# A change to a kernel

A Trainium2 kernel in raw Bass. Each change is traced through the code before it is run; then its result is given, and at the end why.

## The inputs

From the reference program:

~~~python
D_MODEL = 1024
BATCH = 1
SEQ = 512
DEPTH = 2
N_MIXERS = 2
N_NSA_LAYERS = (DEPTH + N_MIXERS - 1) // N_MIXERS
N_DIFF_LAYERS = DEPTH // N_MIXERS
REL_BUCKETS = 32
REL_MAX_DIST = 128
N_BIAS_MAPS = 16
NSA_HEADS = 16
NSA_GROUPS = 4
NSA_HPG = NSA_HEADS // NSA_GROUPS
NSA_HEAD_DIM = D_MODEL // NSA_HEADS
NSA_WIDTH = NSA_HEADS * NSA_HEAD_DIM
NSA_KV = NSA_GROUPS * NSA_HEAD_DIM
CMP_BLOCK = 32
CMP_STRIDE = 16
CMP_HIDDEN = 2 * NSA_HEAD_DIM
SEL_BLOCK = 64
SEL_TOPK = 8
WINDOW = 512
NSA_QBLOCK = 64
NSA_SPLIT_SIZES = [NSA_WIDTH] + [NSA_KV] * 6 + [3 * NSA_HEADS, NSA_WIDTH]
NSA_IN = sum(NSA_SPLIT_SIZES)
DIFF_HEADS = 8
DIFF_HALF = D_MODEL // (2 * DIFF_HEADS)
DIFF_VDIM = 2 * DIFF_HALF
DIFF_WIDTH = DIFF_HEADS * DIFF_VDIM
DIFF_IN = 4 * DIFF_WIDTH
DIFF_QBLOCK = 128
NEG = -1e30
BIG = 1e9
EPS = 1e-6
GRID_W = 64
NA_WIN_ROWS = 8
NA_WIN_COLS = 16
NA_HEADS = 16
NA_HEAD_DIM = D_MODEL // NA_HEADS
MLA_HEADS = 16
MLA_Q_RANK = 384
MLA_KV_RANK = 256
MLA_NOPE = 64
def setup_inputs(seed=0):
    out = dict(first_inputs(seed))
    for name, value in second_inputs(seed + 1).items():
        if name != "x":
            out[name + "_2"] = value
    return out
def setup_inputs(seed=0):
    import zlib
    import numpy as np
    out = dict(_drawn_inputs(seed))
    spreads = {}
    factors = {'diff_lambda_k1': 3.055,
     'diff_lambda_k2': 2.743,
     'norm_g_2': 6.584,
     'na_rpb_2': 8.0,
     'mla_q_norm_2': 8.0,
     'mla_kv_norm_2': 8.0,
     'ple_norm_2': 115.894}
    for name, (base, spread) in spreads.items():
        noise = np.random.default_rng([zlib.crc32(name.encode()), seed]).standard_normal(out[name].shape)
        drawn = base * np.exp(spread * noise) if base else spread * noise
        out[name] = __import__('jax').numpy.asarray(drawn.astype(out[name].dtype))
    for name, factor in factors.items():
        out[name] = (out[name] * factor).astype(out[name].dtype)
    return out
~~~

## The kernel

This version passes the check below. Parts that the changes do not touch are left out, as marked.

~~~python
from contextlib import ExitStack
import numpy as np
import concourse.bass as bass
from concourse import mybir
F32 = mybir.dt.float32
F32R = mybir.dt.float32r
ALU = mybir.AluOpType
ACT = mybir.ActivationFunctionType
AX = mybir.AxisListType.X
P = 128
D = 1024
T = 512
NT = T // P
KC = D // P
UNIT = 2048
EPS = 1e-6
BIG = 3.0e38
MASKED = -1e30
BUCKETS = 32
HEADS = 16
DIFF_HEADS = 8
LAMBDA_INIT = 0.8 - 0.6 * float(np.exp(-0.3))
SPAN = 1024
# ... lines 24 to 27 left out
Q_RANK, KV_RANK = 384, 256
ROPE = 32
PLE = 256
GATES = 3 * HEADS
RUNS = {}
N_UNITS = 0
# ... lines 34 to 40 stand in the diff
                      taken=sum(4 * r["parts"] for r in RUNS.values() if r["taker"] == taker),
                      others=sum(4 * r["parts"] for r in RUNS.values() if r["taker"] != taker))
    N_UNITS += blocks * len(nks)
# ... lines 44 to 51 stand in the diff
_run("diff_v", 2, (4, 4), 512, "tokens")
_run("diff_z", 2, (4, 4), 512, "features")
_run("diff_q", 2, (4, 4), 512, "features")
_run("diff_k", 2, (4, 4), 512, "features")
_run("diff_out", 2, (4, 4), 512, "tokens")
_run("na_v", 2, (4, 4), 512, "tokens")
_run("na_z", 2, (4, 4), 512, "features")
_run("na_q", 2, (4, 4), 512, "features")
_run("na_k", 2, (4, 4), 512, "features")
_run("na_out", 2, (4, 4), 512, "tokens")
_run("ple0_proj", 1, (2,), 1024, "tokens", parts=2)
_run("ple0_gate", 2, (4, 4), 512, "tokens")
# ... lines 64 to 74 left out
def _program(nc, A, out):
    with ExitStack() as ctx:
        def sb(name, cols, dt=F32):
            return ctx.enter_context(nc.sbuf_tensor(name, [P, cols], dt))
        def sem(name):
            return ctx.enter_context(nc.semaphore(name))
# ... lines 81 to 95 left out
        gate = sb("gate", NT * 48)
        subln = sb("subln", DIFF_HEADS)
        SLOTS = 3
        SLOT, BEFORE, NTH = list(range(SLOTS)), [None] * SLOTS, [0] * SLOTS
# ... lines 100 to 108 left out
        w_hi = [ring("w_hi", b, 0, UNIT, F32R) for b in range(SLOTS)]
        w_lo = [ring("w_lo", b, 1, UNIT, F32R) for b in range(SLOTS)]
# ... lines 111 to 120 left out
        split = nc.alloc_sbuf_tensor_at("split", [P, 6 * KC * T], F32R, offset=ARENA_AT)
        x_scratch = nc.dram_tensor("x_scratch", (T, D), F32, kind="Internal").ap()
        psum = ctx.enter_context(nc.psum_tensor("psum", [P, 8, 512], F32))
        def bank(n, width=512):
            return psum[:, n, 0:width]
# ... lines 126 to 130 left out
        w_high, w_ready = sem("w_high"), sem("w_ready")
        w_used = sem("w_used")
        bank_done = sem("bank_done")
        bank_free = {"act": sem("bank_free_act"), "dve": sem("bank_free_dve")}
# ... lines 135 to 144 left out
        split_hi = sem("split_hi")
        x_spilled, x_back = sem("x_spilled"), sem("x_back")
        block = ctx.enter_context(nc.Block())
        LAG = 3
        QH, QL, KH, KL, VH, VL = (n * KC * T for n in range(6))
        class Flow:
            def __init__(self, name, steps, branches, last=None):
# ... lines 152 to 155 left out
                self.scored, self.taken, self.exp = sem(f"{name}_scored"), sem(f"{name}_taken"), sem(f"{name}_exp")
# ... lines 157 to 230 left out
        def _(sp):
            def unit(n):
                sp.dma_start(w_raw[SLOT[n]][:], A["weights"][n]).then_inc(w_loaded[SLOT[n]], 16)
            for t in range(NT):
                sp.dma_start(x[:, t * D:(t + 1) * D], A["x"][t * P:(t + 1) * P]).then_inc(x_in[t], 16)
# ... lines 236 to 239 left out
            for n in range(SLOTS, N_UNITS):
                used, count = consumed(BEFORE[n])
                sp.wait_ge(used, count)
                for f in (nsa_flow, diff_flow, na_flow, mla_flow):
                    if n == RUNS[f.name + "_out"]["unit"] + 2:
                        sp.wait_ge(f.turned, f.steps * (1 if f is diff_flow else 2))
# ... lines 246 to 248 left out
            for t in range(NT):
                sp.wait_ge(chain_normed, final_chain.n + t + 1)
                sp.dma_start(out[t * P:(t + 1) * P, :], at(final_chain.xn + t * D, D)).then_inc(out_written, 16)
# ... lines 252 to 254 left out
        def split_high(act, n, part=0, parts=1):
            b = SLOT[n]
            act.wait_ge(w_loaded[b], 16 * (NTH[n] + 1))
            c = piece(part, parts)
            high = nc.scalar.activation(w_hi[b][:, c], w_raw[b][:, c], ACT.Copy)
            if part + 1 == parts:
                high.then_inc(w_high, 1)
        def split_low(pool, n, part=None, parts=4):
# ... lines 263 to 265 left out
            low = nc.gpsimd.tensor_tensor(w_lo[b][:, c], w_raw[b][:, c], w_hi[b][:, c].bitcast(F32), ALU.subtract)
            if part in (None, parts - 1):
                low.then_inc(w_ready, 1)
        def next_unit(run, i, a):
            return run["unit"] + len(run["nks"]) * (i if run["parts"] == run["blocks"] else 0) + a + 2
        def wait_bank(pe, run, i, j):
            other = "dve" if run["taker"] == "act" else "act"
            pe.wait_ge(bank_free[run["taker"]], run["taken"] + 4 * i + j + 1)
            pe.wait_ge(bank_free[other], run["others"] + j + 1)
# ... lines 275 to 277 left out
        def products(pe, run, i, a, j, banks=4, gated_by=None, between=None, base=0):
            w, nk, u = run["width"], run["nks"][a], len(run["nks"])
            wide = run["parts"] > run["blocks"]
            k0, first = run["k0"] + sum(run["nks"][:a]), 512 * i if wide else 0
            b = SLOT[run["unit"] + a + (0 if wide else u * i)]
            for k in range(nk):
                if between is not None and k == nk // 2:
                    between()
                if gated_by is not None and j == 0:
                    pe.wait_ge(gated_by.gated, gated_by.groups_until(k0 + k))
                for wl, ul in ((0, 1), (1, 0), (0, 0)):
# ... lines 289 to 291 left out
                    if gated_by is not None:
                        uu, at_u = split, at_u + (QL if ul else QH)
                    if wide:
                        uu, at_u = split, WIDE_FROM[run["name"]][ul] + k * T
                    c = k * w + first
                    if run["mode"] == "features":
                        rows = min(w, P)
                        lhs, rhs = ww[:, c + j * P:c + j * P + rows], uu[:, at_u:at_u + T]
                        dst = psum[0:rows, base + j, :]
                    else:
                        lhs, rhs = uu[:, at_u + j * P:at_u + (j + 1) * P], ww[:, c:c + min(w, 512)]
                        dst = bank(j, min(w, 512))
# ... lines 304 to 310 stand in the diff
                for a in range(1 if begun else 0, u):
# ... lines 312 to 320 stand in the diff
                        mm.then_inc(w_used, 1)
        def begin_last(pe, f):
            run = RUNS[f.last]
            pe.wait_ge(w_ready, run["unit"] + 3)
            for j in range(NT):
                mm = products(pe, run, 1, 0, j, base=4)
            mm.then_inc(w_used, 1)
        def last_keys(pe, f, j):
            run = RUNS[f.last]
            pe.wait_ge(w_ready, run["unit"] + 4)
            products(pe, run, 1, 1, j, base=4).then_inc(bank_done, 1)
        def last_taken(f, j):
            return 4 + RUNS[f.last]["taken"] + 4 + j + 1
        def last_keys_high(act, f, j):
            act.wait_ge(bank_done, 4 * (RUNS[f.last]["block"] + 1) + j + 1)
            at_ = KH + (4 + j) * T
            nc.scalar.activation(split[:, at_:at_ + T], bank(4 + j), ACT.Copy).then_inc(split_hi, 1)
        def last_keys_low(dve, f, nth, j):
            dve.wait_ge(split_hi, 4 * (nth + 1) + j + 1)
            hi_, lo_ = KH + (4 + j) * T, KL + (4 + j) * T
            nc.vector.tensor_tensor(split[:, lo_:lo_ + T], bank(4 + j), split[:, hi_:hi_ + T].bitcast(F32), ALU.subtract)\
                .then_inc(bank_free["dve"], 1)
        def project_pool(pool, name, ends=False):
            run = RUNS[name]
            for i in range(run["blocks"]):
# ... lines 346 to 352 stand in the diff
                for a in range(len(run["nks"])):
                    if a + 1 == len(run["nks"]) and take:
                        for j in range(banks):
                            act.wait_ge(bank_done, 4 * (run["block"] + i) + (j + 1 if banks == 4 else 4))
                            if halves:
# ... lines 358 to 364 stand in the diff
            split_next(act, name, 1, 0)
            for j in range(NT):
                if j == 2:
                    compress_turn_scalar(act)
                    split_next(act, name, 1, 1)
                act.wait_ge(bank_done, 4 * (run["block"] + 1) + j + 1)
                take(1, j).then_inc(bank_free["act"], 1)
        def project_vector(dve, name, take, banks=4, halves=False, only=None):
            run = RUNS[name]
            for i in only or range(run["parts"]):
                for j in range(banks):
                    dve.wait_ge(bank_done, 4 * (run["block"] + i) + (j + 1 if banks == 4 else 4))
                    take(i, j).then_inc(bank_free["dve"], 4 // banks if banks != 2 else 1 + 2 * j)
# ... lines 378 to 385 left out
        def split_features_act(high, scale=1.0):
            def take(i, j):
                at_ = high + j * T + i * 4 * T
                return nc.scalar.activation(split[:, at_:at_ + T], bank(j), ACT.Copy, scale=scale)
            return take
        def split_features_dve(name, nth, high, low, scale=1.0):
            def take(i, j):
                nc.vector.wait_ge(split_hi, 4 * (nth + i) + j + 1)
                hi_, lo_ = high + j * T + i * 4 * T, low + j * T + i * 4 * T
                return nc.vector.scalar_tensor_tensor(out=split[:, lo_:lo_ + T], in0=bank(j), scalar=scale,
                                                      in1=split[:, hi_:hi_ + T].bitcast(F32), op0=ALU.mult, op1=ALU.subtract)
            return take
# ... lines 398 to 402 left out
        def split_tokens_dve(nth, high, low):
            def take(i, j):
                nc.vector.wait_ge(split_hi, 4 * (nth + i) + j + 1)
# ... lines 406 to 421 left out
        def split_heads_dve(nth, place):
            def take(i, j):
                nc.vector.wait_ge(split_hi, 4 * (nth + i) + j + 1)
# ... lines 425 to 434 left out
        def near_query_dve(nth):
            def take(i, j):
                nc.vector.wait_ge(split_hi, 4 * (nth + i) + j + 1)
# ... lines 438 to 459 left out
        def load_gain(act, k):
            act.dma_start(gain[k % 2][:], bass.AP(A["gains"].tensor, k * D, [[0, P], [1, D]])).then_inc(gain_in[k % 2], 16)
# ... lines 462 to 483 left out
        def project_turning(pe, c, name, order):
            run = RUNS[name]
            for a, j, turning in order:
                pe.wait_ge(w_ready, run["unit"] + a + 1)
# ... lines 488 to 490 left out
                mm = products(pe, run, 0, a, j, between=None if turning is None else lambda: turn_tile(pe, c, turning))
                if a == 0 and j == 3:
                    mm.then_inc(w_used, 1)
                if a == 1:
                    mm.then_inc(bank_done, 1)
        def square_y(act, c, name, i, j):
            act.wait_ge(bank_done, 4 * (RUNS[name]["block"] + i) + j + 1)
            nc.scalar.activation(at(c.xn + j * D + i * 512, 512), bank(j), ACT.Square, scale=1 / 32,
                                 accum_out=stat_col(Y_LATE if i else Y_EARLY, j)).then_inc(chain_y_square, 1)
        def square_x(act, c, t):
            if c is first_chain:
                act.wait_ge(x_in[t], 16)
            elif c in ple_chains:
                act.wait_ge(bank_free["dve"], 4 + RUNS[("na_out", "mla_out")[ple_chains.index(c)]]["taken"] + 4 + t + 1)
            elif c.post is None:
                act.wait_ge(e_used, 8 * (c is final_chain) + 4 + 4 + t + 1)
# ... lines 507 to 515 left out
        def split_next(act, name, i, a):
            split_high(act, next_unit(RUNS[name], i, a))
# ... lines 518 to 570 left out
        def take_y(dve, c, i, j):
            dve.wait_ge(chain_y_square, c.y + 4 * i + j + 1)
            nc.vector.tensor_tensor(at(Y + j * D + i * 512), bank(j), gain[c.post % 2][:, i * 512:(i + 1) * 512], ALU.mult)\
                .then_inc(bank_free["dve"], 1)
        def add_y(dve, c, name, t):
            run = RUNS[name]
            dve.wait_ge(bank_free["dve"], 4 + run["taken"] + 4 + t + 1)
            dve.wait_ge(chain_y_rstd, c.n - NT + t + 1)
            nc.vector.scalar_tensor_tensor(out=x_tile(t, 0, D), in0=at(Y + t * D, D), scalar=stat_col(Y_RSTD, t),
                                           in1=x_tile(t, 0, D), op0=ALU.mult, op1=ALU.add).then_inc(chain_summed, 1)
# ... lines 581 to 611 left out
        def begin(eng, f):
            run = RUNS[f.name + "_out"]
            eng.wait_ge(bank_free["dve"], 4 + run["taken"] - (4 if f.last else 0))
            eng.wait_ge(bank_free["act"], 4 + run["others"])
        def score_bank(i, m, n):
            return bank(2 * (i % 2) + m, n)
        def exps(act, f, i):
# ... lines 619 to 621 left out
            for m in range(2):
                act.wait_ge(f.taken, 2 * i + m + 1)
                nc.scalar.activation(p_map(f, i, m, n), p_map(f, i, m, n), ACT.Exp, scale=-1.0, bias=stat_of(neg_max, i, m),
                                     accum_out=stat_of(row_sum, i, m)).then_inc(f.exp, 1)
        def first_output(pe, f, j):
            run = RUNS[f.name + "_out"]
            pe.wait_ge(w_ready, run["unit"] + 1)
            pe.wait_ge(f.taken, 2 * (f.steps - 2 + j // 2) + j % 2 + 1)
            mm = products(pe, run, 0, 0, j, gated_by=f)
            if j == 3:
                mm.then_inc(w_used, 1)
        def load_strips(act, f, u):
            if u >= 2:
                act.wait_ge(f.taken, 2 * 4 * f.branches * (u - 1))
# ... lines 636 to 655 left out
        def diff_tensor(pe, f):
            def scores(i):
                u, _, qt, _ = f.list[i]
                n = keys(f, i)
                if i >= 2:
                    pe.wait_ge(f.taken, 2 * i - 2)
                for nth, (a, b) in enumerate(((QL, KH), (QH, KL), (QH, KH))):
                    for m in range(2):
                        lhs = split[64 * m:64 * m + 64, a + u * T + qt * P:a + u * T + qt * P + P]
                        rhs = split[64 * m:64 * m + 64, b + u * T:b + u * T + n]
                        mm = nc.tensor.matmul(score_bank(i, m, n), lhs, rhs, start=(nth == 0), stop=(nth == 2))
                        if nth == 2:
                            mm.then_inc(f.scored, 1)
            def turn(i):
                n = keys(f, i)
                pe.wait_ge(f.p, i + 1)
                if i < 2:
                    pe.wait_ge(bank_free["dve"], last_taken(f, i))
# ... lines 674 to 678 left out
            def values(d):
# ... lines 680 to 685 left out
                for r in range(2):
                    kts = f.list[2 * d + r][3]
                    for kt in kts:
                        pt = pt_cols(2 * d + r, 0, 0).start + kt * P
                        v = kt * D + u * P
                        for nth, (buf, a) in enumerate(((u_lo, VH), (u_hi, VL), (u_hi, VH))):
                            mm = nc.tensor.matmul(head_bank(d, r), buf[:, pt:pt + P], split[:, a + v:a + v + P],
# ... lines 693 to 842 left out
        N_PCT, N_VZ, N_CK, N_PC, N_REP, N_OUT = 16384, 18432, 20480, 20608, 20608, 22656
# ... lines 844 to 847 left out
        def sum_place(f, g, rows=slice(0, P)):
            c = T + (g % 2) * 2 * P
            return out_place(f)[rows, c:c + 2 * P]
        def score_products(f, i, m):
            u, qt, n = f.list[i][0], f.list[i][2], keys(f, i)
            rows = slice(64 * m, 64 * m + 64)
# ... lines 854 to 898 left out
        def pair_tensor(pe, f):
            B = f.branches
            def scores(i):
                if f is nsa_flow and i < 2:
                    pe.wait_ge(bank_free["act"], 4 + RUNS["nsa_out"]["others"] - 2 + 2 * i)
                if i >= 2:
                    pe.wait_ge(f.taken, 2 * i - 2)
                products = [score_products(f, i, m) for m in range(2)]
                for nth in range(3):
                    for m in range(2):
                        mm = nc.tensor.matmul(score_place(f, i, m), *products[m][nth], start=(nth == 0),
                                              stop=(nth == 2 and f is not mla_flow))
                        if nth == 2 and f is not mla_flow:
                            mm.then_inc(f.scored, 1)
            def rotary_scores(steps):
# ... lines 914 to 917 left out
                for nth in range(3):
                    for i, m, pairs in products:
                        mm = nc.tensor.matmul(score_place(f, i, m), *pairs[nth], start=False, stop=(nth == 2))
                        if nth == 2:
                            mm.then_inc(f.scored, 1)
            def turn(i):
# ... lines 924 to 926 left out
                for m in range(2):
# ... lines 928 to 930 left out
                    elif f.last:
                        pe.wait_ge(bank_free["dve"], last_taken(f, m))
# ... lines 933 to 935 left out
            def values(d, m):
# ... lines 937 to 941 left out
                if f.last and m == 0 and g < 2:
                    pe.wait_ge(bank_free["dve"], last_taken(f, 2 + g))
# ... lines 944 to 947 left out
                for kt in order:
                    a, b = (tiles.index(kt) if kt in tiles else None for tiles in (few, more))
                    dst = o.rearrange("p (r c) -> p r c", r=2) if kt in shared else o[:, P:2 * P] if a is None else o[:, 0:P]
                    for nth, buf in enumerate((u_lo, u_hi)):
                        mm = nc.tensor.matmul(dst, value_place(f, d, m, kt), pt_pair(buf, d, m, a, b),
# ... lines 953 to 955 left out
                if f is nsa_flow and br == 0:
                    j, kv = u % 4, 2 * (u // 4) + m
                    for place in (N_PC, N_PCT):
                        c = place + kv * T + 2 * h * P
                        mm = nc.tensor.matmul(o, split[:, N_VZ + (kv * 4 + j) * P:N_VZ + (kv * 4 + j + 1) * P],
                                              split[:, c:c + 2 * P], start=False, stop=False, skip_group_check=True)
                mm.then_inc(f.pv, 1)
# ... lines 963 to 986 left out
        def pair_vector(dve, f):
            B = f.branches
            def score(i):
# ... lines 990 to 994 left out
                for m in range(2):
                    dve.wait_ge(f.scored, 2 * i + m + 1)
                    nc.vector.tensor_tensor_reduce(
                        out=p_map(f, i, m, n), in0=score_bank(i, m, n), in1=bias_of(f, i, m), scale=-1.0,
                        scalar=BIG, op0=ALU.add, op1=ALU.min, accum_out=stat_of(neg_max, i, m)).then_inc(f.taken, 1)
# ... lines 1000 to 1034 left out
        def pair_scalar(act, f):
# ... lines 1036 to 1043 left out
            def low_out(g):
# ... lines 1045 to 1047 left out
                nc.scalar.activation(out_place(f)[64:P, 0:T], psum[64:P, 6 + g % 2, :], ACT.Copy).then_inc(f.low_out, 1)
# ... lines 1049 to 1127 left out
        def load_compress(act):
            act.dma_start(at(N_CONST, 256), A["compress"]).then_inc(cmp_in, 16)
# ... lines 1130 to 1163 left out
        def setup_vector(dve):
            dve.sem_inc(bank_free["dve"], 4)
            dve.sem_inc(bank_free["act"], 4)
            dve.sem_inc(e_used, 4)
# ... lines 1168 to 1177 left out
            done("dve", nc.vector.tensor_tensor(neg_lam[:, 0:1], neg_lam[:, 3:4], neg_lam[:, 2:3], ALU.subtract))
            settle("dve", dve)
            done("dve", nc.vector.tensor_scalar(neg_lam[:, 0:1], neg_lam[:, 0:1], -LAMBDA_INIT, None, ALU.add))
        cmp_sum, cmp_in = sem("cmp_sum"), sem("cmp_in")
        cmp_x, cmp_hi, cmp_lo = sem("cmp_x"), sem("cmp_hi"), sem("cmp_lo")
        cmp_kv, cmp_kv_taken, cmp_s = sem("cmp_kv"), sem("cmp_kv_taken"), sem("cmp_s")
        cmp_shifted, cmp_exp = sem("cmp_shifted"), sem("cmp_exp")
        cmp_ck, cmp_pct, cmp_pct_high, cmp_pct_taken = sem("cmp_ck"), sem("cmp_pct"), sem("cmp_pct_high"), sem("cmp_pct_taken")
        XQ, PART = 32 * 4 * CMP // 4, 4 * CMP
        def x_part(q, low):
            u = split[:, 8 * q * 2 * PART:8 * (q + 1) * 2 * PART]
            return u.rearrange("p (o b c) -> p o b c", o=8, b=2)[:, :, low, :]
        def x_quarter(q):
            return at(N_X + q * XQ, XQ).rearrange("p (o c) -> p o c", o=8)
        def hidden_of(side):
            return at(N_HID + side * PART, PART)
        def compress_blocks_vector(dve):
            dve.wait_ge(cmp_in, 32)
            dve.wait_ge(bank_free["dve"], 4 + RUNS["nsa_k"]["taken"] + 4)
# ... lines 1197 to 1203 left out
            act.wait_ge(cmp_x, 4)
            for q in range(4):
                nc.scalar.activation(x_part(q, 0), x_quarter(q), ACT.Copy).then_inc(cmp_hi, 1)
        def compress_low_vector(dve):
            for q in range(4):
# ... lines 1209 to 1236 stand in the diff
            for side in range(2):
                ins = nc.vector.tensor_tensor(hidden_of(side), bank(4 + side, PART), hidden_of(side), ALU.add)
            ins.then_inc(cmp_sum, 1)
        def compress_hidden_scalar(act):
            act.wait_ge(cmp_sum, 1)
            nc.scalar.activation(at(N_HID, 2 * PART), at(N_HID, 2 * PART), ACT.Silu).then_inc(cmp_x, 1)
        def compress_repeat_vector(dve):
            dve.wait_ge(cmp_x, 5)
            for g in range(4):
                q = 2 * (g % 2) + g // 2
                dst = at(N_REP + g * P, P).rearrange("p (j c) -> p j c", j=4)[:, :, 0:CMP]
                src = at(N_HID + PART + q * CMP, CMP).unsqueeze(1).to_broadcast([P, 4, CMP])
                nc.vector.tensor_copy(dst, src).then_inc(cmp_ck, 1)
        def compress_heads_tensor(pe):
            n = 4 * CMP
            pe.wait_ge(cmp_x, 5)
            nc.tensor.matmul(bank(6, n), w2_k, hidden_of(0), start=True, stop=True).then_inc(cmp_kv, 1)
            pe.wait_ge(cmp_ck, 4)
            for g in range(4):
                mm = nc.tensor.matmul(psum[:, 7, g * 64:(g + 1) * 64], at(N_REP + g * P, P), w2_v, start=True, stop=True)
            mm.then_inc(cmp_kv, 1)
# ... lines 1258 to 1273 left out
        def value_bank(j):
            return psum[32 * j:32 * j + 32, 7, 0:256].rearrange("p (k c) -> p k c", k=4)
# ... lines 1276 to 1281 left out
            for j in range(4):
                nc.vector.tensor_tensor(value_part(j, 1), value_bank(j), value_part(j, 0).bitcast(F32), ALU.subtract)\
                    .then_inc(cmp_kv_taken, 1)
        gates_done, gates_turned = sem("gates_done"), sem("gates_turned")
        def gates_of(eng_rows=GATES):
# ... lines 1287 to 1300 stand in the diff
            tr.then_inc(gates_turned, 1)
# ... lines 1302 to 1308 stand in the diff
                        rows = slice(64 * half, 64 * half + 64)
                        a, c = q + (4 * gp + j) * T + qt * P, N_CK + 64 * low + 32 * gp
                        o = (j * NT + qt) * 32
                        mm = nc.tensor.matmul(psum[:, 4 + 2 * gp + half, o:o + 32], split[rows, a:a + P],
                                              split[rows, c:c + 32], start=(nth == 0), stop=(nth == 2))
                        if j == 3 and qt == NT - 1 and nth == 2:
                            mm.then_inc(cmp_s, 1)
# ... lines 1316 to 1321 left out
        def compress_softmax_vector(dve):
# ... lines 1323 to 1343 left out
            dve.wait_ge(bank_free["act"], 4 + RUNS["nsa_gate"]["taken"] + 4)
# ... lines 1345 to 1369 left out
        def ple_tensor(pe, c, nth):
# ... lines 1371 to 1373 left out
            for i in range(2):
                pe.wait_ge(w_ready, run["unit"] + 1)
                for j in range(NT):
                    wait_bank(pe, run, i, j)
                    products(pe, run, i, 0, j).then_inc(bank_done, 1)
# ... lines 1379 to 1382 left out
        def residual_scalar(act, c, nth):
            name, proj = ("na_out", "mla_out")[nth], RUNS[f"ple{nth}_proj"]
# ... lines 1385 to 1389 left out
            def take_p(i, j):
                act.wait_ge(bank_done, 4 * (proj["block"] + i) + j + 1)
                nc.scalar.activation(at(PP + j * D + i * 512), bank(j), ACT.Copy).then_inc(bank_free["act"], 1)
# ... lines 1393 to 1409 left out
        def residual_vector(dve, c, nth):
            name = ("na_out", "mla_out")[nth]
            run = RUNS[name]
            def add_late(j):
                dve.wait_ge(bank_done, 4 * (run["block"] + 1) + j + 1)
                add_residual(1, j).then_inc(bank_free["dve"], 1)
# ... lines 1416 to 1449 left out
        def gate_scalar(act, c, nth):
            name = f"ple{nth}_gate"
            run = RUNS[name]
            def take(i, j):
                act.wait_ge(bank_done, 4 * (run["block"] + i) + j + 1)
                act.wait_ge(e_used, 8 * nth + 4 * i + j + 1)
                nc.scalar.activation(at(SIG + j * 512), bank(j), ACT.Sigmoid).then_inc(bank_free["act"], 1)
# ... lines 1457 to 1484 left out
        def gate_vector(dve, c, nth):
            run = RUNS[f"ple{nth}_gate"]
            def take(i, j):
                dve.wait_ge(bank_free["act"], 4 + run["taken"] + 4 * i + j + 1)
                nc.vector.tensor_tensor(at(SIG + j * 512), at(SIG + j * 512), at(PP + j * D + i * 512), ALU.mult).then_inc(e_mul, 1)
# ... lines 1490 to 1535 left out
        MLA_SCALE = (64 + ROPE) ** -0.5
# ... lines 1537 to 1543 left out
        def latent_squares(act):
            run = RUNS["mla_ckv"]
            for t in range(NT):
                act.wait_ge(bank_free["dve"], 4 + run["taken"] + t + 1)
# ... lines 1548 to 1593 left out
        def mla_rope_vector(dve):
# ... lines 1595 to 1601 left out
            dve.wait_ge(bank_free["dve"], 4 + run["taken"] + 4)
# ... lines 1603 to 1610 left out
        def mla_q_scalar(act):
            run = RUNS["mla_q"]
            for i in range(2):
                for j in range(NT):
                    act.wait_ge(bank_done, 4 * (run["block"] + i) + j + 1)
                    at_ = QH + j * T + i * 4 * T
                    nc.scalar.activation(split[:, at_:at_ + T], bank(j), ACT.Copy, scale=MLA_SCALE).then_inc(split_hi, 1)
# ... lines 1618 to 1622 left out
        def mla_q_vector(dve):
            halves = split_features_dve("mla_q", 20, QH, QL, MLA_SCALE)
# ... lines 1625 to 1629 left out
            for i in range(4):
                for j in range(NT):
                    dve.wait_ge(bank_done, 4 * (run["block"] + i) + j + 1)
                    if i < 2:
                        halves(i, j).then_inc(bank_free["dve"], 1)
                    elif i == 2:
                        nc.vector.scalar_tensor_tensor(out=rope_sum(j), in0=bank(j), scalar=MLA_SCALE, in1=COS,
                                                       op0=ALU.mult, op1=ALU.mult).then_inc(bank_free["dve"], 1)
                    else:
                        if j:
                            dve.wait_ge(rope_high, 2 + j)
                        nc.vector.scalar_tensor_tensor(out=at(ROPE_TMP), in0=bank(j), scalar=MLA_SCALE, in1=SIN,
                                                       op0=ALU.mult, op1=ALU.mult).then_inc(bank_free["dve"], 1)
                        dve.wait_ge(bank_free["dve"], 4 + run["taken"] + 4 * i + j + 1)
                        nc.vector.tensor_tensor(rope_sum(j), rope_sum(j), at(ROPE_TMP), ALU.add).then_inc(rope_high, 1)
                        if j:
                            low_rope(j - 1)
            low_rope(3)
        @block.tensor
        def _(pe):
            setup_tensor(pe)
            turn_tile(pe, first_chain, 0)
# ... lines 1652 to 1662 stand in the diff
            project_tensor(pe, "nsa_out", gated_by=nsa_flow, only=(0,), begun=True)
            project_tensor(pe, "nsa_out", gated_by=nsa_flow, only=(1,),
                           between={(1, 1, 3): lambda: turn_tile(pe, diff_chain, 0)})
            project_turning(pe, diff_chain, "diff_v", INTERLEAVED)
            project_tensor(pe, "diff_v", only=(1,))
            for name in ("diff_z", "diff_q"):
                project_tensor(pe, name)
            project_tensor(pe, "diff_k", only=(0,))
# ... lines 1671 to 1673 left out
            project_tensor(pe, "diff_out", gated_by=diff_flow, only=(0,), begun=True)
# ... lines 1675 to 1684 left out
            project_tensor(pe, "na_out", gated_by=na_flow, only=(1,),
                           between={(1, 1, 3): lambda: turn_tile(pe, ple_chains[0], 0)})
# ... lines 1687 to 1699 left out
            project_tensor(pe, "mla_out", gated_by=mla_flow, only=(1,),
                           between={(1, 1, 3): lambda: turn_tile(pe, ple_chains[1], 0)})
            ple_tensor(pe, ple_chains[1], 1)
            gate_tensor(pe, ple_chains[1], "ple1_gate", None)
        @block.scalar
        def _(act):
            setup_scalar(act)
            first_scalar(act)
            load_gain(act, 1)
            load_compress(act)
            setup_rows_scalar(act)
            project_scalar(act, "nsa_v", split_heads_act(by_group), halves=True)
# ... lines 1712 to 1725 stand in the diff
            project_scalar(act, "nsa_z", silu_x, only=(0,))
            compress_softmax_scalar(act)
            last_z_scalar(act, "nsa_z", silu_x)
            pair_scalar(act, nsa_flow)
            act.wait_ge(nsa_flow.taken, 2 * nsa_flow.steps)
            load_gain(act, 2)
            act.wait_ge(nsa_flow.gated, 2 * KC)
            for t in range(NT):
                act.dma_start(x[:, t * D:(t + 1) * D], A["x"][t * P:(t + 1) * P]).then_inc(x_back, 16)
            chain_scalar(act, diff_chain, "nsa_out")
            for r in range(8):
                rows = slice(r % 2 * 64, r % 2 * 64 + 64)
# ... lines 1738 to 1749 left out
            act.wait_ge(diff_flow.taken, 2 * diff_flow.steps)
# ... lines 1751 to 1753 left out
            for t in range(NT):
                act.dma_start(x[:, t * D:(t + 1) * D], x_scratch[t * P:(t + 1) * P]).then_inc(x_back, 16)
# ... lines 1756 to 1769 left out
            act.wait_ge(na_flow.taken, 2 * na_flow.steps)
# ... lines 1771 to 1773 left out
            for t in range(NT):
                act.dma_start(x[:, t * D:(t + 1) * D], x_scratch[t * P:(t + 1) * P]).then_inc(x_back, 16)
# ... lines 1776 to 1779 left out
            for t in range(NT):
                act.dma_start(x_scratch[t * P:(t + 1) * P], x[:, t * D:(t + 1) * D]).then_inc(x_spilled, 16)
# ... lines 1782 to 1789 left out
            for j in range(NT):
                latent_high(act, j)
                act.wait_ge(bank_done, 4 * (RUNS["mla_z"]["block"] + 1) + j + 1)
                silu_x(1, j).then_inc(bank_free["act"], 1)
            split_next(act, "mla_z", 1, 1)
            project_scalar(act, "mla_k", split_features_act(KH), halves=True)
            project_scalar(act, "mla_v", split_heads_act(by_head), halves=True)
# ... lines 1797 to 1801 left out
            for t in range(NT):
                act.dma_start(x[:, t * D:(t + 1) * D], x_scratch[t * P:(t + 1) * P]).then_inc(x_back, 16)
            load_p(act, 1)
            residual_scalar(act, ple_chains[1], 1)
            gate_scalar(act, final_chain, 1)
# ... lines 1807 to 1813 stand in the diff
            for name in ("diff_v", "diff_z", "diff_q"):
                project_pool(pool, name)
            project_pool(pool, "diff_k", ends=True)
            diff_pool(pool, diff_flow)
            chain_pool(pool, na_chain, "diff_out")
# ... lines 1819 to 1833 left out
        @block.vector
        def _(dve):
# ... lines 1836 to 1838 left out
            project_vector(dve, "nsa_v", split_heads_dve(0, by_group), halves=True)
            project_vector(dve, "nsa_k", to_features(N_KC), only=(0,))
            compress_blocks_vector(dve)
            compress_low_vector(dve)
            def low_keys(i, j):
                dve.wait_ge(split_hi, 4 + j + 1)
# ... lines 1845 to 1855 stand in the diff
            project_vector(dve, "diff_v", split_tokens_dve(4, VH, VL), halves=True)
            project_vector(dve, "diff_q", split_features_dve("q", 6, QH, QL, 0.125), halves=True)
            project_vector(dve, "diff_k", split_features_dve("k", 8, KH, KL), halves=True, only=(0,))
            diff_vector(dve, diff_flow)
            chain_vector(dve, na_chain, "diff_out", 2 * 16 * NT)
            project_vector(dve, "na_v", split_heads_dve(10, by_head), halves=True)
            project_vector(dve, "na_q", near_query_dve(12), halves=True)
            project_vector(dve, "na_k", split_features_dve("k", 14, KH, KL), halves=True, only=(0,))
# ... lines 1864 to 1884 left out
def _bias_rows(table):
# ... lines 1886 to 1891 left out
    rows = np.full((HEADS, SPAN), MASKED, np.float32)
# ... lines 1893 to 1912 left out
def _units(w, run):
    units = []
    for i in range(run["blocks"]):
        k = 0
        for nk in run["nks"]:
            part = w[k * P:(k + nk) * P, i * run["width"]:(i + 1) * run["width"]]
            u = np.zeros((P, UNIT), w.dtype)
            u[:, :nk * run["width"]] = part.reshape(nk, P, run["width"]).transpose(1, 0, 2).reshape(P, -1)
            units.append(u)
            k += nk
    return units
def _layout(inputs):
    f = {k: np.asarray(v) for k, v in inputs.items()}
    w = f["nsa_w_in"][0]
# ... lines 1927 to 1933 stand in the diff
        mats[f"diff_{name}"] = f["diff_w_in"][0][:, n * D:(n + 1) * D]
        mats[f"na_{name}"] = f["na_w_in_2"][0][:, n * D:(n + 1) * D]
    mats["diff_out"], mats["na_out"], mats["mla_out"] = f["diff_w_out"][0], f["na_w_out_2"][0], f["mla_w_out_2"][0]
    w = f["mla_w_in_2"][0]
    mats["mla_cq"], mats["mla_ckv"] = w[:, :Q_RANK], w[:, Q_RANK:Q_RANK + KV_RANK]
    r = w[:, Q_RANK + KV_RANK:Q_RANK + KV_RANK + ROPE]
    swapped = np.concatenate([r[:, 16:], r[:, :16]], 1)
    mats["mla_rope"] = np.concatenate([r] * 4 + [swapped] * 4, 1)
    mats["mla_z"] = w[:, Q_RANK + KV_RANK + ROPE:]
    q = f["mla_w_qb_2"][0].reshape(Q_RANK, HEADS, 96)
    stacked = np.array([4 * r + o for r in range(4) for o in (0, 2, 1, 3)])
    mats["mla_q"] = np.concatenate([
        q[:, :, :64].reshape(Q_RANK, D), q[:, stacked, 64:96].reshape(Q_RANK, 512),
        np.concatenate([q[:, stacked, 80:96], q[:, stacked, 64:80]], 2).reshape(Q_RANK, 512)], 1)
    k = f["mla_w_kvb_2"][0].reshape(KV_RANK, HEADS, P)
    mats["mla_k"], mats["mla_v"] = k[:, :, :64].reshape(KV_RANK, D), k[:, :, 64:].reshape(KV_RANK, D)
    for i in range(2):
# ... lines 1951 to 1960 stand in the diff
    latent[:Q_RANK], latent[Q_RANK:Q_RANK + KV_RANK] = f["mla_q_norm_2"][0], f["mla_kv_norm_2"][0]
    gains = [f["norm_pre"][0], f["norm_post"][0], f["norm_pre"][1], f["norm_post"][1], f["norm_g_2"][0],
             f["ple_norm_2"][0], f["norm_g_2"][1], latent, f["ple_norm_2"][1], f["final_norm_2"]]
    twice = lambda a: np.concatenate([a, a], 0)
    data = dict(
        x=f["x"][0], weights=np.stack(units), gains=np.stack(gains),
        subln=f["diff_subln"][0].reshape(DIFF_HEADS, P).T,
        compress=np.concatenate([twice(f["nsa_cmp_w2_k"][0].T).T, f["nsa_cmp_w2_v"][0],
                                 np.concatenate([f["nsa_cmp_pe_k"][0].T, f["nsa_cmp_pe_v"][0].T], 0), np.zeros((P, 32), w1.dtype)], 1),
        lambdas=np.concatenate([f[f"diff_lambda_{n}"] for n in ("q1", "k1", "q2", "k2")], 1),
# ... lines 1971 to 1984 left out
~~~

## The check

Each version is built for the chip and then run in the instruction-level simulator with its race detector on. The run must end, and the outputs must be finite and agree with the reference within bounds. A version can fail by a data race, a semaphore race, a deadlock, NaN or inf, wrong values, a read of memory that it has not written, or a refusal by the build. The simulator fills memory that was never written with NaN and refuses most reads of bytes that still belong to an earlier tile. The race detector takes semaphore waits and drains, with what follows from them, as order. Queue order serves between TensorE's matmuls and transposes, except in the row-tile case below; on another engine it does not order a compute instruction's write after an earlier compute instruction's read, whatever the distance. It also counts as data races, when nothing orders them, two engines on one PSUM bank and 32-partition quadrant, reads included; two matmuls from different row tiles of one tiling mode into one bank and quadrant; and two Pool instructions in which different Q7 cores both read or both write the same 16 partitions, the cores being counted from each operand's start partition. A wait on an engine's compute instruction covers its earlier compute instructions. Most reads of SBUF or PSUM bytes last written under another tensor's name are refused, padding included.

## Change 1, to the kernel above

~~~diff
--- before.py
+++ after.py
@@ -34,7 +34,7 @@
 N_BLOCKS = 0
 def _run(name, blocks, nks, width, mode, k0=0, parts=None):
     global N_UNITS, N_BLOCKS
-    taker = "act" if name.endswith(("_z", "gate", "cmp", "proj")) else "dve"
+    taker = "act" if name.endswith(("_z", "gate", "cmp0", "cmp1", "proj")) else "dve"
     parts = parts or blocks
     RUNS[name] = dict(name=name, blocks=blocks, nks=nks, width=width, mode=mode, k0=k0, parts=parts,
                       unit=N_UNITS, block=N_BLOCKS, taker=taker,
@@ -44,8 +44,10 @@
     N_BLOCKS += parts
 _run("nsa_v", 1, (4, 4), 512, "tokens")
 _run("nsa_k", 2, (4, 4), 512, "features")
-_run("nsa_cmp", 1, (16, 16), 128, "compress")
-_run("nsa_q", 2, (4, 4), 512, "features")
+_run("nsa_cmp0", 1, (16,), 128, "compress")
+_run("nsa_q0", 1, (4, 4), 512, "features")
+_run("nsa_cmp1", 1, (16,), 128, "compress")
+_run("nsa_q1", 1, (4, 4), 512, "features")
 _run("nsa_gate", 1, (8,), GATES, "features")
 _run("nsa_z", 2, (4, 4), 512, "features")
 _run("nsa_out", 2, (4, 4), 512, "tokens")
@@ -304,7 +306,7 @@
                     mm = nc.tensor.matmul(dst, lhs, rhs, start=(a == 0 and k == 0 and (wl, ul) == (0, 1)),
                                           stop=(a + 1 == u and k + 1 == nk and (wl, ul) == (0, 0)))
             return mm
-        def project_tensor(pe, name, banks=4, gated_by=None, only=None, between=None, begun=False):
+        def project_tensor(pe, name, banks=4, gated_by=None, only=None, between=None, begun=False, base=0):
             run = RUNS[name]
             u = len(run["nks"])
             for i in only or range(run["parts"]):
@@ -312,9 +314,9 @@
                     pe.wait_ge(w_ready, run["unit"] + (0 if run["parts"] > run["blocks"] else u * i) + a + 1)
                     for j in range(banks):
                         if a == 0:
-                            wait_bank(pe, run, i, j if banks == 4 else 3)
+                            wait_bank(pe, run, i, j)
                         mm = products(pe, run, i, a, j, banks, gated_by,
-                                      between.get((i, a, j)) if between else None)
+                                      between.get((i, a, j)) if between else None, base=base)
                         if a + 1 == u:
                             mm.then_inc(bank_done, 4 // banks)
                     if a + 1 < u:
@@ -346,7 +348,7 @@
                 for a in range(len(run["nks"])):
                     if not (ends and i == run["blocks"] - 1 and a == len(run["nks"]) - 1):
                         split_low(pool, next_unit(run, i, a))
-        def project_scalar(act, name, take=None, banks=4, halves=False, only=None):
+        def project_scalar(act, name, take=None, banks=4, halves=False, only=None, split_at=None):
             run = RUNS[name]
             wide = run["parts"] > run["blocks"]
             for i in only or range(run["parts"]):
@@ -358,7 +360,9 @@
                                 take(i, j).then_inc(split_hi, 1)
                             else:
                                 take(i, j).then_inc(bank_free["act"], 4 // banks)
-                    if not (wide and i == 0):
+                            if j == split_at:
+                                split_high(act, next_unit(run, i, a))
+                    if not (wide and i == 0) and (a == 0 or split_at is None):
                         split_high(act, next_unit(run, i, a))
         def last_z_scalar(act, name, take):
             run = RUNS[name]
@@ -1209,28 +1213,27 @@
                 dve.wait_ge(cmp_hi, q + 1)
                 nc.vector.tensor_tensor(x_part(q, 1), x_quarter(q), x_part(q, 0).bitcast(F32), ALU.subtract)\
                     .then_inc(cmp_lo, 1)
-        def compress_hidden_tensor(pe):
-            run = RUNS["nsa_cmp"]
+        def compress_hidden_tensor(pe, a):
+            run = RUNS[f"nsa_cmp{a}"]
             pe.wait_ge(cmp_lo, 4)
-            for a in range(2):
-                b = SLOT[run["unit"] + a]
-                pe.wait_ge(w_ready, run["unit"] + a + 1)
-                for o in range(16):
-                    for w in (w_lo, w_hi):
-                        for side in range(2):
-                            rows = slice(64 * side, 64 * side + 64)
-                            c = (16 * a + o) * 2 * PART
-                            mm = nc.tensor.matmul(
-                                bank(4 + side, 2 * PART), w[b][rows, o * P:(o + 1) * P], split[rows, c:c + 2 * PART],
-                                start=(a == 0 and o == 0 and w is w_lo), stop=(a == 1 and o == 15 and w is w_hi))
-                mm.then_inc(*((w_used, 1) if a == 0 else (bank_done, 4)))
+            b = SLOT[run["unit"]]
+            pe.wait_ge(w_ready, run["unit"] + 1)
+            for o in range(16):
+                for w in (w_lo, w_hi):
+                    for side in range(2):
+                        rows = slice(64 * side, 64 * side + 64)
+                        c = (16 * a + o) * 2 * PART
+                        mm = nc.tensor.matmul(
+                            bank(4 + side, 2 * PART), w[b][rows, o * P:(o + 1) * P], split[rows, c:c + 2 * PART],
+                            start=(a == 0 and o == 0 and w is w_lo), stop=(a == 1 and o == 15 and w is w_hi))
+            mm.then_inc(bank_done, 4)
             pe.sem_inc(bank_free["act"], 4)
         def compress_hidden_vector(dve):
             dve.wait_ge(cmp_lo, 4)
             nc.vector.memset(at(N_REP, 4 * P), 0.0)
             nc.vector.memset(split[:, N_VZ:N_VZ + HEADS * P].bitcast(F32), 0.0)
             done("dve", nc.vector.memset(split[:, N_CK:N_CK + 128].bitcast(F32), 0.0))
-            dve.wait_ge(bank_done, 4 * RUNS["nsa_cmp"]["block"] + 4)
+            dve.wait_ge(bank_done, 4 * RUNS["nsa_cmp1"]["block"] + 4)
             for side in range(2):
                 done("dve", nc.vector.tensor_copy(hidden_of(side), bank(4 + side)[:, PART:2 * PART]))
             settle("dve", dve)
@@ -1287,14 +1290,15 @@
             return at(N_KC, T, 0, eng_rows)
         def gates_scalar(act):
             run = RUNS["nsa_gate"]
+            act.sem_inc(bank_free["act"], 3)
             act.wait_ge(bank_done, 4 * run["block"] + 4)
-            nc.scalar.activation(gates_of(), psum[0:GATES, 0, :], ACT.Sigmoid).then_inc(gates_done, 1)
-            act.wait_ge(gates_done, 1)
-            act.sem_inc(bank_free["act"], 3)
+            nc.scalar.activation(gates_of(), psum[0:GATES, 4, :], ACT.Sigmoid).then_inc(gates_done, 1)
+        def gates_turned_scalar(act):
             act.wait_ge(gates_turned, 1)
             nc.scalar.activation(gate[:], bank(3, NT * GATES), ACT.Copy).then_inc(bank_free["act"], 1)
         def gates_tensor(pe):
             pe.wait_ge(gates_done, 1)
+            pe.wait_ge(bank_free["dve"], RUNS["nsa_gate"]["others"] + 4)
             for t in range(NT):
                 tr = nc.tensor.transpose(bank(3, NT * GATES)[:, t * GATES:(t + 1) * GATES], gates_of()[:, t * P:(t + 1) * P],
                                          ident[0:GATES, 0:GATES])
@@ -1302,7 +1306,8 @@
         def compress_scores_tensor(pe, gp, j):
             if (gp, j) == (0, 0):
                 pe.wait_ge(cmp_kv_taken, 6)
-                pe.wait_ge(bank_free["dve"], 4 + RUNS["nsa_q"]["taken"] + 8)
+                pe.wait_ge(bank_free["dve"], 4 + RUNS["nsa_q1"]["taken"] + 4)
+                pe.wait_ge(gates_done, 1)
             for qt in range(NT):
                 for nth, (q, low) in enumerate(((QL, 0), (QH, 1), (QH, 0))):
                     for half in range(2):
@@ -1652,11 +1657,11 @@
             turn_tile(pe, first_chain, 1)
             project_turning(pe, first_chain, "nsa_v", HALF_BY_HALF)
             project_tensor(pe, "nsa_k")
-            compress_hidden_tensor(pe)
-            project_tensor(pe, "nsa_q", only=(0,))
-            compress_heads_tensor(pe)
-            project_tensor(pe, "nsa_q", only=(1,))
-            project_tensor(pe, "nsa_gate", banks=1)
+            compress_hidden_tensor(pe, 0)
+            project_tensor(pe, "nsa_q0")
+            compress_hidden_tensor(pe, 1)
+            project_tensor(pe, "nsa_q1", between={(0, 0, 2): lambda: compress_heads_tensor(pe)})
+            project_tensor(pe, "nsa_gate", banks=1, base=4)
             project_tensor(pe, "nsa_z", only=(0,), between={(0, a, j): beside_first_z(pe, a, j) for a in range(2) for j in range(NT)})
             project_tensor(pe, "nsa_z", only=(1,), between={(1, 1, 2): lambda: compress_turn_tensor(pe)})
             pair_tensor(pe, nsa_flow)
@@ -1712,14 +1717,22 @@
             project_scalar(act, "nsa_k", only=(0,))
             compress_blocks_scalar(act)
             project_scalar(act, "nsa_k", lambda i, j: nc.scalar.activation(split[:, KH + j * T:KH + (j + 1) * T], bank(j), ACT.Copy),
-                           halves=True, only=(1,))
-            project_scalar(act, "nsa_cmp")
+                           halves=True, only=(1,), split_at=0)
+            project_scalar(act, "nsa_cmp0")
+            project_scalar(act, "nsa_q0", split_features_act(QH, 0.125), halves=True, split_at=1)
             compress_hidden_scalar(act)
-            project_scalar(act, "nsa_q", split_features_act(QH, 0.125), halves=True, only=(0,))
+            project_scalar(act, "nsa_cmp1")
+            split_next(act, "nsa_q1", 0, 0)
             compress_heads_scalar(act)
-            project_scalar(act, "nsa_q", split_features_act(QH, 0.125), halves=True, only=(1,))
+            take_q1 = split_features_act(QH + 4 * T, 0.125)
+            for j in range(NT):
+                act.wait_ge(bank_done, 4 * RUNS["nsa_q1"]["block"] + j + 1)
+                take_q1(0, j).then_inc(split_hi, 1)
+                if j == 1:
+                    split_next(act, "nsa_q1", 0, 1)
             gates_scalar(act)
             project_scalar(act, "nsa_gate")
+            gates_turned_scalar(act)
             act.wait_ge(chain_normed, first_chain.n + NT)
             load_strips(act, nsa_flow, 0)
             load_strips(act, nsa_flow, 1)
@@ -1807,7 +1820,7 @@
         @block.gpsimd
         def _(pool):
             first_pool(pool)
-            for name in ("nsa_v", "nsa_k", "nsa_cmp", "nsa_q", "nsa_gate", "nsa_z"):
+            for name in ("nsa_v", "nsa_k", "nsa_cmp0", "nsa_q0", "nsa_cmp1", "nsa_q1", "nsa_gate", "nsa_z"):
                 project_pool(pool, name)
             pair_pool(pool, nsa_flow)
             chain_pool(pool, diff_chain, "nsa_out")
@@ -1845,11 +1858,11 @@
                 return nc.vector.tensor_tensor(split[:, KH + 4 * T + j * T:KH + 5 * T + j * T], bank(j),
                                                split[:, KH + j * T:KH + (j + 1) * T].bitcast(F32), ALU.subtract)
             project_vector(dve, "nsa_k", low_keys, only=(1,))
+            project_vector(dve, "nsa_q0", split_features_dve("q", 2, QH, QL, 0.125))
             compress_hidden_vector(dve)
-            project_vector(dve, "nsa_q", split_features_dve("q", 2, QH, QL, 0.125), only=(0,))
             compress_repeat_vector(dve)
             compress_heads_vector(dve)
-            project_vector(dve, "nsa_q", split_features_dve("q", 2, QH, QL, 0.125), only=(1,))
+            project_vector(dve, "nsa_q1", split_features_dve("q", 3, QH + 4 * T, QL + 4 * T, 0.125))
             compress_softmax_vector(dve)
             pair_vector(dve, nsa_flow)
             chain_vector(dve, diff_chain, "nsa_out", 16 * NT)
@@ -1927,7 +1940,7 @@
     kv = [w[:, D + 256 * n:D + 256 * (n + 1)] for n in range(6)]
     slots = np.array([(2 * gp + half) * 4 + j for gp in range(2) for j in range(4) for half in range(2)])
     cols = (slots[:, None] * 64 + np.arange(64)).reshape(-1)
-    mats = {"nsa_q": w[:, :D][:, cols], "nsa_k": np.concatenate([m[:, 64 * g:64 * g + 64] for g in range(4) for m in kv[:2]] + [kv[2], kv[4]], 1),
+    mats = {"nsa_q0": w[:, :D][:, cols[:512]], "nsa_q1": w[:, :D][:, cols[512:]], "nsa_k": np.concatenate([m[:, 64 * g:64 * g + 64] for g in range(4) for m in kv[:2]] + [kv[2], kv[4]], 1),
             "nsa_v": np.concatenate([kv[3], kv[5]], 1), "nsa_gate": w[:, 2560:2608], "nsa_z": w[:, 2608:][:, cols],
             "nsa_out": f["nsa_w_out"][0][cols]}
     for n, name in enumerate(("q", "k", "v", "z")):
@@ -1951,10 +1964,10 @@
         mats[f"ple{i}_gate"], mats[f"ple{i}_proj"] = f["ple_w_gate_2"][i], f["ple_w_proj_2"][i]
     units = []
     for name, run in RUNS.items():
-        if name == "nsa_cmp":
+        if name in ("nsa_cmp0", "nsa_cmp1"):
             w1 = [f[n][0].reshape(32, 64, P).transpose(1, 0, 2).reshape(64, 32 * P) for n in ("nsa_cmp_w1_k", "nsa_cmp_w1_v")]
             w1 = np.concatenate(w1, 0)
-            units += [w1[:, :UNIT], w1[:, UNIT:]]
+            units.append(w1[:, :UNIT] if name == "nsa_cmp0" else w1[:, UNIT:])
         else:
             units += _units(mats[name], run)
     latent = np.zeros(D, np.float32)
~~~

### Trace

1. The hunks in order.
- `_run`: the taker suffixes become "cmp0" and "cmp1".
- Run list: `nsa_cmp` is split into one-unit `nsa_cmp0` and `nsa_cmp1`. `nsa_q` is split into `nsa_q0` and `nsa_q1`, interleaved with them.
- `project_tensor`: gains `base`, and `wait_bank` takes the plain `j`.
- `project_scalar`: gains `split_at`, which moves one weight split in among the takes.
- `compress_hidden_tensor`: runs once per half `a`. Each call gives `bank_done` 4 and `bank_free["act"]` 4. `w_used` is gone.
- `compress_hidden_vector`: waits for the cmp1 block.
- Gates: matmul and sigmoid move to bank 4, the `sem_inc` of 3 comes earlier, and the turn copy is separate. `gates_tensor` and `compress_scores_tensor` gain waits.
- The tensor, scalar, gpsimd and vector programs are reordered. `q1` is produced with offset `4 * T`.
- `_layout`: the q matrix is cut into columns 0..511 and 512..1023, and the two compress units are handed out singly.

2. Run counters. Blocks: v 0, k 1-2, cmp0 3, q0 4, cmp1 5, q1 6, gate 7, z 8-9. Units: v 0-1, k 2-5, cmp0 6, q0 7-8, cmp1 9, q1 10-11, gate 12, z 13-16. `taken`/`others`: q0 12/4, q1 16/8, gate 8/20, z 12/20. The setup adds 4 to both semaphores. For q0 at j=0, dve >= 13 is the first take of the second k block (4+4+4+1), and act >= 5 is met by 4+4 after cmp0's `pe.sem_inc`. For q1 at j=3, dve >= 20 is q0's last take, and act >= 12 is 4+4+4. The counts agree.

3. Weight splits on ScalarE, which must keep unit order. k with `only=(0,)` gives 4, 5. k's second part gives 6 at a=0 and 7 at j=0, and the trailing call is skipped because `split_at` is 0. cmp0 gives 8. q0 gives 9 at a=0 and 10 at j=1. cmp1 gives 11. Then `split_next(act, "nsa_q1", 0, 0)` gives 12, j=1 of q1 gives 13, and gate gives 14. None is missing or doubled. The Pool order by `next_unit` is the same 6..14.

4. Does moving unit 9 stall anything? cmp1 on TensorE waits `w_ready` 10. Unit 9 is split at q0's a=0, before the takes. It needs unit 6 consumed, and cmp0's last matmul signals that by `bank_done`, as a one-unit run such as gate does. The function `consumed` is left out. `compress_hidden_scalar` waits `cmp_sum`, which needs `bank_done` 24 from cmp1, which needs only units through 9. No cycle appears there.

5. `compress_heads_tensor` inside q1 at (0,0,2). It waits `cmp_x` 5 from ScalarE's Silu and `cmp_ck` 4 from VectorE, both of which precede their q1 takes. q1's second unit, 11, is split before `compress_heads_scalar`. This place closes.

6. Gate in bank 4. The output is `psum[0:48, 4, :]`. The last readers of bank 4 are the VectorE adds ending in `cmp_sum`. ScalarE waits on that before raising `cmp_x` to 5, and TensorE waits `cmp_x` 5 before gate. The sigmoid read is followed by `gates_done`, and `compress_scores_tensor` now waits on it before using bank 4. The bank is ordered.

7. Bank 3 for the turned gates. `gates_tensor` waits dve >= 20+4 = 24, which is q1's fourth take (4+12+4+4). z at j=3 waits act >= 16. The count is 12, then 15 by `sem_inc`, then 16 by the copy. z at j=0..2 meets 13..15 and still waits dve 21..23 for q1's takes. These counts hold. Where `beside_first_z` calls `gates_tensor` is left out.

8. Now the SBUF side of the interleaving. `QH, QL, KH, KL, VH, VL = (n * KC * T ...)` with KC*T = 4096 puts QH at columns 0..4095 and QL at 4096..8191 of `split`. `x_part(q, low)` takes `split[:, 8 * q * 2 * PART:8 * (q + 1) * 2 * PART]`, so the compress input is also in `split`, starting at column 0. With 512 tokens, blocks of 32 and stride 16 there are 31 blocks, so PART = 124 (128 if CMP is padded to 32). The four quarters fill 64*PART columns, 0..7935.

9. Which columns does each half read? `c = (16 * a + o) * 2 * PART`. For a=0: o=0 reads 0..247 and o=15 ends at 3967. For a=1: o=0 reads 3968..4215, o=8 reads 5952..6199, and o=15 ends at 7935. With PART = 128 the second half is 4096..8191. So cmp1 reads most of the QL area under either size.

10. What does q0 write before cmp1? ScalarE writes high halves at `high + j * T`, columns 0..2047, after q0's `bank_done`. These lie inside cmp0's reads, which TensorE finished earlier, so they are ordered and outside cmp1's range. VectorE writes `lo_ = QL + j * T`: j=0 is 4096..4607, j=1 is 4608..5119, j=3 is 5632..6143. Every one lies in cmp1's range 3968..7935.

11. Is there an order between those VectorE writes and cmp1's reads? The tensor program is `project_tensor(pe, "nsa_q0")` then `compress_hidden_tensor(pe, 1)`. The latter waits `cmp_lo` 4, long met, and `w_ready` 10, whose splits need none of q0's takes. It has no wait on `bank_free["dve"]`. On VectorE, `project_vector(dve, "nsa_q0", ...)` waits only `bank_done` 17..20 and `split_hi`, so take j=0 may run while TensorE is still on q0's j=1..3. Its next wait on cmp1 is in `compress_hidden_vector`, after the takes.

12. Could an ordering arise from the old order? Before the change, both compress units ran on TensorE ahead of any q matmul, so q's `bank_done` covered them all. Splitting the run removed that cover for the second half. The write has no path before or after the read. Even if the writes win, the compress hidden sums take low parts of q as input, so the values would be wrong too. The same columns are written by one engine and read by another, without order.

13. Host side, briefly: q0 takes `cols[:512]`, q1 `cols[512:]`, matching offset `4 * T`. The `nth` values 2 and 3 match `split_hi`: 4*2 for q0 and 4*3 for q1. The compress units are `w1[:, :UNIT]` and `w1[:, UNIT:]`, so both keep their data.

14. Weighing: semaphore counts, unit order and PSUM banks hold where printed. The fault that stands is VectorE's q0 low write to `split` columns 4096..6143 against cmp1's matmul reads of 3968..7935. Nothing orders them on any schedule, so the race detector should report it before output values are compared. The forecast is a data race.

Verdict before the run: it fails with a data race (chance of passing: 4 in 100).

### Result

The version failed with a data race.

~~~text
RaceCondition: Single-core race (core 0)
READ(split_66) without proper synchronization with prior op WRITE(split_66) which is DVE instruction #42, but this READ is only synchronized with DVE instructions through #41.
Prior Instruction I-13649 : DVE TensorScalarPtr wait:S[split_hi]>=9 out=[dt.float32r@split_66_set+4096:[[24576, 128], [1, 512]]] in=[dt.float32@psum_set:[[4096, 128], [1, 512]], 0.125, dt.float32@split_66_set:[[24576, 128], [1, 512]]] op0=AluOpType.mult reverse0=False op1=AluOpType.subtract reverse1=False apply_transpose=False is_tensor_scalar_addr=False is_scalar_tensor_tensor=True is_tensor_tensor_scan=False negate_second_output=False  update:S[bank_free_dve]++1
Current Instruction I-809 :  PE Matmult wait:S[w_ready]>=10 out=[dt.float32@psum_set+2048:[[4096, 128], [1, 248]]] in=[dt.float32r@split_66_set+3968:[[24576, 64], [1, 248]], dt.float32r@w_lo0_54_set:[[2048, 64], [1, 128]]] start_tensor_calc=False stop_tensor_calc=False tile_size=(64, 128) tile_position=(0, 0) 
~~~

## Trying a fix

Steps 8 to 11 found this fault. DVE #42, waiting `split_hi` >= 9, writes 4096..4607 of `split_66`; PE I-809, waiting only `w_ready` >= 10, begins reading at 3968, so PART is 124. VectorE must wait for `nsa_cmp1`'s `bank_done` before q0's low takes; ScalarE's columns 0..2047 need nothing.

~~~diff
--- before.py
+++ after.py
@@ -1859,4 +1859,5 @@
                                                split[:, KH + j * T:KH + (j + 1) * T].bitcast(F32), ALU.subtract)
             project_vector(dve, "nsa_k", low_keys, only=(1,))
+            dve.wait_ge(bank_done, 4 * RUNS["nsa_cmp1"]["block"] + 4)
             project_vector(dve, "nsa_q0", split_features_dve("q", 2, QH, QL, 0.125))
             compress_hidden_vector(dve)
~~~

The wait for 24 puts every read of `nsa_cmp1` before the four low writes. It closes no cycle: unit 9 is split before ScalarE's q0 takes, `nsa_cmp1` uses banks 4 and 5 and awaits no q0 take, and q1, which needs bank_free["dve"] >= 17, follows it on TensorE. No count changes. What remains is a second fault behind the first, likely around the left-out `consumed` or `beside_first_z`, so a pass is probable but not certain. Chance of passing: 80 in 100.

The patched version passed the check.

The pass confirms that the wait orders q0's low writes after cmp1's reads; the patched version was not run on a chip. It cures the fault: all four takes write columns that cmp1 reads. It gives up the overlap of those takes with cmp1's matmuls; ScalarE's high takes keep theirs.

## Why change 1 failed

The deciding rule is the check's: accesses by two engines to the same `split` columns, at least one of them a write, need order through waits. Before the change both compress halves ran ahead of any q matmul, so q's `bank_done` covered all their reads. The Trainium skill's architecture overview calls unsynced concurrent access to the same memory a real hazard, so a chip could read q's low halves as compress input (not run).

The trace in hindsight. The forecast was right, and steps 9 to 11 decided it. Step 8 left PART open between 124 and 128, because CMP is left out; the message fixes 124. Step 4 left `consumed` unseen, and step 7 the place of `gates_tensor`. The patched version keeps the counts, the order of the weight splits and the gate's bank unchanged, so its pass settles those doubts for the simulator.

To carry over. When a run is split so that another projection sits between its halves, compare the columns the later half still reads with those the inserted projection's takes write, and find the wait that orders each overlap.
